# A change to a kernel

A Trainium2 kernel in raw Bass. Each change is traced through the code before it is run; then its result is given, and at the end why.

## The inputs

From the reference program:

~~~python
D_MODEL = 2048
BATCH = 1
SEQ = 256
DEPTH = 1
ATTN_WIDTH = D_MODEL // 2
ATTN_HEAD_DIM = 128
N_ATTN_HEADS = ATTN_WIDTH // ATTN_HEAD_DIM
SSM_WIDTH = D_MODEL - ATTN_WIDTH
SSM_HEAD_DIM = 64
N_SSM_HEADS = SSM_WIDTH // SSM_HEAD_DIM
N_SSM_GROUPS = 2
SSM_HEADS_PER_GROUP = N_SSM_HEADS // N_SSM_GROUPS
D_STATE = 128
SSM_CONV = 4
SSM_CHUNK = 256
SSM_CONV_CH = SSM_WIDTH + 2 * N_SSM_GROUPS * D_STATE
MOBA_BLOCK = 256
MOBA_TOPK = 3
MOBA_Q_CHUNK = 32
REL_BUCKETS = 32
REL_MAX_DIST = 128
FFN_DIM = 5632
FFN_CONV = 3
IN_COLS = 3 * ATTN_WIDTH + 2 * SSM_WIDTH + 2 * N_SSM_GROUPS * D_STATE + N_SSM_HEADS
EPS = 1e-6
GRID_W = 64
MEM_LEN = 256
NA_HEADS = 8
NA_HEAD_DIM = 128
NA_WIDTH = NA_HEADS * NA_HEAD_DIM
NA_ROWS_MAX = 8
NA_COLS = 16
MLA_HEADS = 8
MLA_Q_RANK = 512
MLA_KV_RANK = 256
MLA_NOPE_DIM = 128
MLA_ROPE_DIM = 64
MLA_V_DIM = 128
MLA_QK_DIM = MLA_NOPE_DIM + MLA_ROPE_DIM
MLA_WIDTH = MLA_HEADS * MLA_V_DIM
ROPE_THETA = 10000.0
Q_BLOCK = 128
X_HEADS = 4
def setup_inputs(seed=0):
    out = dict(first_inputs(seed))
    for name, value in second_inputs(seed + 1).items():
        if name != "x":
            out[name + "_2"] = value
    return out
def setup_inputs(seed=0):
    import zlib
    import numpy as np
    out = dict(_drawn_inputs(seed))
    spreads = {}
    factors = {'norm_mix_g': 2.761,
     'conv_ssm_b': 8.0,
     'd_skip': 4.111,
     'ssm_norm_g': 3.47,
     'norm_ffn_g': 3.278,
     'conv_ffn_b': 8.0,
     'ln_mix_2': 2.926,
     'q_norm_2': 8.0,
     'kv_norm_2': 4.916,
     'na_out_norm_2': 5.122,
     'mla_out_norm_2': 5.479,
     'ln_mem_2': 8.0,
     'mem_norm_2': 8.0,
     'ln_ffn_2': 5.037,
     'final_norm_2': 2.789}
    for name, (base, spread) in spreads.items():
        noise = np.random.default_rng([zlib.crc32(name.encode()), seed]).standard_normal(out[name].shape)
        drawn = base * np.exp(spread * noise) if base else spread * noise
        out[name] = __import__('jax').numpy.asarray(drawn.astype(out[name].dtype))
    for name, factor in factors.items():
        out[name] = (out[name] * factor).astype(out[name].dtype)
    return out
~~~

## The kernel

This version passes the check below. Parts that the changes do not touch are left out, as marked.

~~~python
from contextlib import ExitStack
import numpy as np
import concourse.bass as bass
from concourse import mybir
F32 = mybir.dt.float32
F32R = mybir.dt.float32r
I32 = mybir.dt.int32
ALU = mybir.AluOpType
ACT = mybir.ActivationFunctionType
AX_X = mybir.AxisListType.X
P = 128
D = 2048
S = 256
FF = 5632
FC = FF // P
EPS = 1e-6
MASKED = -3.0e38
TILE = 2048
HALF = TILE // 2
RAW = 4
SLOTS = 4
HD = 128
NH = 8
XH = 4
STATE_HEADS = 16
REL = 512
NA_W = 127
GRID = 64
STREAM = [("xk", 16), ("xv", 16), ("xs", 8), ("dt", 1), ("bz", 12), ("qkv", 24), ("wb", 8), ("wa", 8), ("up", 88), ("down", 44),
          ("win2", 32), ("uq", 3), ("ukv", 2), ("wa2", 8), ("wb2", 8), ("xq", 16), ("xo", 16), ("gu", 88),
          ("down2", 44)]
T0, _t = {}, 0
for _name, _n in STREAM:
    T0[_name] = _t
    _t += _n
TILES = _t
H0 = {k: 2 * v for k, v in T0.items()}
GROUPS = [("msum", 1), ("xk", 4), ("xv", 4), ("xs", 2), ("dt", 1), ("bz", 3), ("qkv", 6), ("wb", 4), ("wa", 4), ("up", 22), ("down", 2),
          ("wc", 2), ("wq", 1), ("krot", 1), ("wk", 5), ("uq", 3), ("rot", 1), ("ukv", 4), ("wa2", 4),
          ("wb2", 4), ("xq", 4), ("xo", 4), ("gu", 22), ("down2", 2)]
G0, _g = {}, 0
for _name, _n in GROUPS:
    G0[_name] = _g
    _g += _n
ADA_ORDER = [1, 0, 2, 4, 3, 5]
ADA_PSUM = 7
ADA_RINGS = [(80, [13312, 14336, 8192, 9216]), (112, [13312, 14336, 0, 1024]), (140, [13312, 14336, 10240, 15360]),
             (160, [13312, 14336, 6144, 7168]), (192, [13312, 14336])]
ADA_AT, ADA_TURN, ADA_LAST, ADA_SEM = [], [], [], []
_count, _user, _n = [0] * 4, [None] * 4, 0
for _end, _places in ADA_RINGS:
    for _k in range(_end - _n):
        _i = _k % len(_places)
        _count[_i] += 1
        ADA_AT.append(_places[_i])
        ADA_TURN.append(_count[_i])
        ADA_LAST.append(_user[_i])
        ADA_SEM.append(_i)
        _user[_i] = _n + _k
    _n = _end
ADA_Z, ADA_Q, ADA_X = 80, 112, 140
VEC = [("c", 16), ("b_ada", 96), ("mix_g", 16), ("attn_g", 8), ("ssm_g", 8), ("cs_w", 48),
       ("cs_b", 12), ("dskip", 8), ("ffn_g", 16), ("cf_b", 88), ("cf_w", 264),
       ("fin_g", 16), ("lnmix_g", 16), ("q_g", 4), ("kv_g", 2), ("na_g", 8), ("mla_g", 8),
       ("lnmem_g", 16), ("mem_g", 16), ("lnffn_g", 16), ("dtb", 16), ("alog", 16)]
V0, _v = {}, 0
for _name, _n in VEC:
    V0[_name] = _v
    _v += _n
NVEC = _v
CONST = [("tri", 256), ("after", 128), ("ident", 128), ("cos", 256), ("sin", 256), ("rot", 128),
         ("window", 64)]
C0, _c = {}, 0
for _name, _n in CONST:
    C0[_name] = _c
    _c += _n
NCONST = _c
SPLITS = [("mem", 4, 1), ("mix", 4, 1), ("moba", 2, 0), ("mixs", 2, 0), ("moba2", 6, 0), ("lnmix", 4, 1),
          ("qkv", 2, 1), ("na", 8, 0), ("mla", 8, 0), ("lnmem", 4, 1), ("xo", 4, 0), ("lnffn", 4, 1)]
# ... lines 80 to 90 left out
K0 = {"mem": 0, "mix": 4, "ffn": 8, "lnmix": 12, "qkv": 20, "lnmem": 22, "lnffn": 26}
NORM = {_n: _i + 1 for _i, _n in enumerate(["mem", "mix", "mixs", "moba", "ffn", "lnmix", "qkv", "na", "mla",
# ... lines 93 to 100 left out
def ssm_until(h):
    return H0["qkv"] + 6 + 26 * h // 16
def moba_until(i):
    if i < 8:
        return H0["qkv"] + 40 + i + 1
    return H0["wb"] + 12 * (i - 7) // 8
# ... lines 107 to 112 left out
def block_program(nc, stream, ada, xT, memT, vecs, consts, onehot, relb, rpb_dram, fin_row, out, rel_small,
                  rel_dram, k_dram, v_dram):
    ctx = ExitStack()
    with ctx:
# ... lines 117 to 160 left out
        ps = ctx.enter_context(nc.psum_tensor("ps", [P, 8, 512], F32))
# ... lines 162 to 204 left out
        half_used = sem("half_used")
        evac = [sem("evac0"), sem("evac1")]
# ... lines 207 to 209 left out
        dve_step = sem("dve_step")
# ... lines 211 to 215 left out
        rel_ps, rel_row = sem("rel_ps"), sem("rel_row")
# ... lines 217 to 271 left out
        def _(sp):
# ... lines 273 to 304 left out
            for t in range(4, T0["up"]):
# ... lines 306 to 336 left out
            stream_tiles(165, T0["down"] + 6)
            stream_tiles(T0["down"] + 6, T0["win2"])
# ... lines 339 to 368 left out
        def _(act):
# ... lines 370 to 445 left out
            for q in range(4):
# ... lines 447 to 450 left out
                operand("mem", q, 4 * q, 0)
# ... lines 452 to 455 left out
            def spill_out(g, dst):
                G = G0["xk"] + g
# ... lines 458 to 475 left out
            for h in range(2, 64):
# ... lines 477 to 492 left out
                if h in (44, 50, 57):
                    g = (44, 50, 57).index(h)
                    group_done(40 + 8 * g)
                    G = G0["xv"] + g
# ... lines 497 to 511 left out
            G = G0["xv"] + 3
# ... lines 513 to 521 left out
            hx, hb, hq = H0["xs"], H0["bz"], H0["qkv"]
# ... lines 523 to 527 left out
            for j in range(4):
                his(hx + 4 + 2 * j, 2)
# ... lines 530 to 533 left out
            his(hx + 12, 1)
            conv_silu(G0["xs"], xs_r[:, 0:4, :], 0)
            his(hx + 13, 8)
            half_out(4)
            conv_silu(G0["xs"] + 1, xs_r[:, 4:8, :], 1)
            his(hb + 3, 9)
            conv_silu(G0["bz"], bc_r[:, :, :], 0)
# ... lines 541 to 543 left out
            his(hb + 12, 5)
            half_out(5)
            his(hb + 17, 2)
            for j in range(2):
                group_done(hb + 16 + 8 * j)
                G = G0["bz"] + 1 + j
# ... lines 550 to 552 left out
                if j == 0:
                    his(hb + 19, 8)
# ... lines 555 to 557 left out
            def qkv_out(g):
                G = G0["qkv"] + g
# ... lines 560 to 571 left out
            def beside(a, b):
                for h in range(a, b):
                    hi(None, h + 3)
                    if h + 1 == H0["wb"]:
                        mixs_high(1)
                    if h + 2 == H0["wb"]:
                        mixs_high(0)
                    if h < H0["wb"] and (h + 1 - hq) % 8 == 0:
                        qkv_out((h - hq) // 8)
            def segment_in(h):
                if h >= 2:
                    act.wait_ge(seg_summed, h - 1)
                r, tri = seg_in[:, h % 2, :], const("tri")
                act.activation(r[:, 0:S], tri, ACT.Copy, scale=dts[:, 11, h:h + 1])
                act.activation(r[:, S:S + P], tri[:, 0:P], ACT.Copy, scale=dts[:, 11, 16 + h:17 + h])\
                   .then_inc(seg_ready, 1)
            beside(hq, hq + 4)
            for tt in range(2):
                for hf in range(2):
                    act.wait_ge(xt_ready, 2 * tt + hf + 1)
                    act.copy(xtok(tt, hf * 512, 512), ps[:, 4 + 2 * tt + hf, :]).then_inc(xt_copied, 1)
            act.wait_ge(dts_ready, 1)
            segment_in(0)
            segment_in(1)
            beside(hq + 4, ssm_until(0))
            for h in range(STATE_HEADS):
                act.wait_ge(seg_summed, h + 1)
                e = ps[:, 6 + h % 2, 0:384]
                act.activation(e, e, ACT.Exp).then_inc(decay_ready, 1)
                if h + 2 < STATE_HEADS:
                    segment_in(h + 2)
                beside(ssm_until(h), ssm_until(h + 1))
            act.wait_ge(y_ready, STATE_HEADS)
            act.wait_ge(scr_stored, 80)
            load_bias(0, "moba", 0)
            load_bias(1, "moba", 1)
            for q in range(2):
                act.wait_ge(y_done, 4 * q + 4)
                act.activation(xs_r[:, 4 * q:4 * q + 4, :], z_r[:, 4 * q:4 * q + 4, :], ACT.Square).then_inc(zsq_ready, 1)
            beside(ssm_until(STATE_HEADS), moba_until(-1))
            def moba_operand(u):
# ... lines 613 to 621 stand in the diff
                    moba_operand(u - 1)
            moba_operand(7)
            beside(moba_until(15), H0["wa"])
            def residual_ready(name):
                def wait(q):
                    if name in ("down", "down2") and q >= 2:
                        act.wait_ge(evac_b, 2 * (name == "down2") + q - 1)
                    else:
                        G = G0[name] + q
                        act.wait_ge(evac[G % 2], G // 2 + 1)
                return wait
            ha, hu = H0["wa"], H0["up"]
            his(ha + 3, 1)
            for q in range(3):
                his(ha + 4 + 4 * q, 4)
                residual_ready("wa")(q)
                square2(K0["ffn"] + q, res_quad(q))
            his(ha + 16, 4)
            k = K0["ffn"] + 3
            act.wait_ge(sq2_done, k - 1)
            for p in range(2):
                act.wait_ge(last_res, p + 1)
                act.activation(sq2(k)[:, 2 * p:2 * p + 2, :], res_quad(3)[:, 2 * p:2 * p + 2, :], ACT.Square)\
                   .then_inc(sq2_ready if p else last_sq, 1)
            for p in range(8):
                act.wait_ge(fs_ready, p + 1)
                act.wait_ge(half_used, hu)
                for j in range(2):
                    c = 2 * p + j
                    ins = act.activation(a_hi[:, c, :], ffn_pair(p)[:, j, :], ACT.Identity, bias=mod[:, 4, c:c + 1])
                ins.then_inc(fh_ready, 1)
            his(hu + 4, 4)
            def ffn_silu(par, G, i=None):
                act.wait_ge(evac[G % 2], G // 2 + 1 if i is None else i + (G // 2 + 1))
                act.activation(conv[:, par, 0:2, :], conv[:, par, 0:2, :], ACT.Silu).then_inc(silu_ready, 1)
            def hidden_high(name, n):
                if name == "down":
# ... lines 659 to 670 left out
            def down(name, between):
# ... lines 672 to 676 left out
            def second_sums(name, g, i=None):
                halves = H0[name] + 8 * g + 8
                act.wait_ge(half_used, halves if i is None else i * 16 + halves)
                taken = g - 1 if name == "up" else 22 + g - 3
# ... lines 681 to 683 left out
            his(H0["up"] + 8, 4)
            second_sums("up", 0)
            his(H0["up"] + 12, 2)
            ffn_silu(0, G0["up"])
            his(H0["up"] + 14, 2)
            with act.Fori(0, 10) as i:
                for p in range(2):
                    his(H0["up"] + 16 + 8 * p, 4, h=i * 16)
                    second_sums("up", 1 + p, i)
                    his(H0["up"] + 20 + 8 * p, 2, h=i * 16)
                    ffn_silu((1 + p) % 2, G0["up"] + 1 + p, i)
                    his(H0["up"] + 22 + 8 * p, 2, h=i * 16)
            down_head("down")
            second_sums("up", 21)
            ffn_silu(1, G0["up"] + 21)
# ... lines 699 to 703 left out
            def fin_operand(q, free):
                residual_ready("down")(q)
# ... lines 706 to 709 left out
                act.wait_ge(sq2_ready, K0["lnmix"] + 2 * q + 1)
                gained(res_quad(q), res_quad(q), lambda j: col("fin_g", 4 * q + j)).then_inc(fg_ready, 1)
                act.wait_ge(fg_ready, q + 1)
                square2(K0["lnmix"] + 2 * q + 1, res_quad(q))
            def fin_between(n):
                if n in (14, 17):
                    q = (n - 14) // 3
                    fin_operand(q, H0["down"])
                    fin_squares(q)
            down("down", fin_between)
            hw2, hu2 = H0["win2"], H0["uq"]
            his(hw2, 4)
            fin_operand(2, H0["down"] + 84)
            fin_operand(3, H0["down"] + 88)
            his(hw2 + 4, 2)
            fin_squares(2)
            his(hw2 + 6, 1)
            fin_squares(3)
            his(hw2 + 7, 11)
            def win2_evacuated(g):
                G = win2_group(g)
                act.wait_ge(evac[G % 2], G // 2 + 1)
            t_qkv = tmp_before("qkv")
            win2_evacuated(0)
            square2(K0["qkv"], ckv_r[:, 0:4, :])
            act.wait_ge(sq2_ready, K0["qkv"] + 1)
            gained(ckv_r[:, 0:4, :], ckv_r[:, 0:4, :], lambda j: col("q_g", j)).then_inc(tmp_ready, 1)
            his(hw2 + 18, 6)
            win2_evacuated(1)
            square2(K0["qkv"] + 1, ckv_r[:, 4:6, :], 2)
            act.wait_ge(sq2_ready, K0["qkv"] + 2)
            gained(ckv_r[:, 4:6, :], ckv_r[:, 4:6, :], lambda j: col("kv_g", j), 2).then_inc(tmp_ready, 1)
            his(hw2 + 24, 16)
            act.wait_ge(sq2_done, K0["qkv"] + 2)
# ... lines 744 to 753 stand in the diff
                    act.copy(a_hi[:, 8:12, :], ckv_r[:, 0:4, :]).then_inc(ah_ready, 1)
                if i == 3:
                    act.wait_ge(tmp_ready, t_qkv + 2)
                    act.wait_ge(half_used, hw2 + 59)
                    act.copy(a_hi[:, 12:14, :], ckv_r[:, 4:6, :]).then_inc(ah_ready, 1)
                if i in (14, 15):
                    j = i - 14
                    G = G0["ukv"] + 2 + j
                    group_done(H0["ukv"] + 3 + j)
                    if j == 0:
                        act.wait_ge(tok_ready, 3)
                    for t in range(2):
                        ins = act.activation(v2_r[:, t, 512 * j:512 * j + 512], acc_tok(G)[:, t, :], ACT.Copy,
                                             scale=tok(1, t))
                    ins.then_inc(evac[G % 2], 1)
            def late_operand(u):
                h = u - 8
                head_operand(u, q_r[:, h, :] if h < 8 else qn_r[:, h - 8, :], h, head_gain(h),
# ... lines 772 to 781 stand in the diff
            late_operand(23)
            hb2, hx = H0["wb2"], H0["xq"]
            his(hb2 + 5, 2)
            act.wait_ge(r_ready, NORM["mla"])
            act.wait_ge(al_ready, al_before("mla") + 8)
            for j in range(4):
                act.dma_start(kx_r[:, 4 * j:4 * j + 4, :], k_dram[j].rearrange("p (c t) -> p c t", t=S))\
                   .then_inc(reload_done, 16)
                act.dma_start(vx_r[:, :, 512 * j:512 * j + 512], v_dram[j].rearrange("p (t n) -> p t n", t=2))\
                   .then_inc(reload_done, 16)
            def operand_of(name, q, from_, free, gain):
                residual_ready(from_)(q)
                with_gain(name, q, lambda j: col(gain, 4 * q + j))
                operand(name, q, 4 * q, free)
            his(hb2 + 7, 3)
            operand_of("lnmem", 0, "wb2", hb2, "lnmem_g")
            square2(K0["lnmem"], res_quad(0))
            his(hb2 + 10, 4)
            operand_of("lnmem", 1, "wb2", hb2, "lnmem_g")
            square2(K0["lnmem"] + 1, res_quad(1))
            his(hb2 + 14, 6)
            for q in range(2, 4):
                operand_of("lnmem", q, "wb2", hx, "lnmem_g")
            his(hx + 4, 2)
            square2(K0["lnmem"] + 2, res_quad(2))
            his(hx + 6, 1)
            square2(K0["lnmem"] + 3, res_quad(3))
            his(hx + 7, 4)
            def exp_x(u):
                act.wait_ge(max_ready, u + 1)
                for qt in range(2):
                    ins = act.activation(prob[:, u % 2, qt * S:(qt + 1) * S], ps[:, 4, qt * S:(qt + 1) * S],
                                         ACT.Exp, bias=small[:, 4 * (u % 2) + qt:4 * (u % 2) + qt + 1],
                                         scale=512 ** -0.5,
# ... lines 816 to 820 left out
            def xo_high(q, src):
                act.wait_ge(half_used, hx + 26 + 2 * q)
                act.copy(a_hi[:, 4 * q:4 * q + 4, :], src).then_inc(ah_ready, 1)
            for x in range(4):
                h0 = hx + 8 * x + 8
# ... lines 826 to 916 left out
            down("down2", fin2_between)
# ... lines 918 to 925 left out
        def _(pe):
# ... lines 927 to 999 left out
                    pe.wait_ge(evac[G % 2], G // 2)
                wait_half(h)
                if al is not None and s % 2 == 0:
                    al_quad(al + s // 2 + 1)
                if kind == "T":
                    half_T(h, acc(G), c0 + 2 * s, s == 0, s == per - 1)
                else:
                    half_N(h, acc_tok(G), c0 + 2 * s, s == 0, s == per - 1)
            def ada_sum(s, bank=7, at=0):
                pe.wait_ge(acc_out, min(2 * s + 2, ADA_PSUM))
                if 2 * s + 2 > ADA_PSUM:
                    pe.wait_ge(ada_used, 32 * (s + 1))
                if s:
                    pe.wait_ge(mod_ready, s)
                for c in range(16):
                    mm = pe.matmul(ps[:, bank, at + c:at + c + 1], ada_acc[:, c * P:(c + 1) * P], ones[:, 0:1],
                                   start=True, stop=True, skip_group_check=True)
                mm.then_inc(ada_summed, 1)
            def row_sums(name, *sums_):
                pe.wait_ge(r_ready, NORM[name])
                for o, parts in sums_:
                    for k, r in enumerate(parts):
                        mm = pe.matmul(o, ones[:, :], r, start=k == 0, stop=k == len(parts) - 1,
                                       skip_group_check=True)
                mm.then_inc(r_summed, 1)
            def transposed(src, o):
                for t in range(2):
                    mm = pe.transpose(o[:, t * P:(t + 1) * P], src[:, t * P:(t + 1) * P], ident)
                mm.then_inc(tok_ps, 1)
            ident = const("ident")
            pe.wait_ge(ones_ready, 1)
            pe.wait_ge(rel_landed, 32)
            pe.matmul(ps[0:8, 1, 0:S], tab_rel, tab_hot[:, 0:S],
                      start=True, stop=True).then_inc(rel_ps, 1)
# ... lines 1034 to 1040 stand in the diff
                    pe.wait_ge(s_const, 16)
                    pe.wait_ge(acc_out, 2)
                    row_sums("mix", (ps[:, 6, 0:S], early4))
                    pe.wait_ge(row_ready, 1)
                    transposed(row_c, ps[:, 7, S:2 * S])
                    ada_sum(0)
                if n == 60:
                    ada_sum(1)
                if n < 32:
                    half_of("T", "xk", n, al=al_before("mem") if n < 8 else None)
                else:
                    half_of("N", "xv", n - 32)
            groups("T", "xs", 0, 2, al=al_before("mix"))
            G, h = G0["dt"], H0["dt"]
            pe.wait_ge(evac[G % 2], G // 2)
            wait_half(h)
            wait_half(h + 1)
            o = acc_tok(G)[0:16, 0, 0:S]
            for k in range(16):
                w = slice(k * 16, (k + 1) * 16)
                pe.matmul(o, w_hi[:, h % 4, w], a_hi[:, k, :], start=k == 0, stop=False, skip_group_check=True)
                pe.matmul(o, w_hi[:, h % 4, w], a_lo[:, k, :], start=False, stop=False, skip_group_check=True)
                mm = pe.matmul(o, w_lo[:, h % SLOTS, w], a_hi[:, k, :], start=False, stop=k == 15,
                               skip_group_check=True)
            mm.then_inc(half_used, 2)
            def turn_steps():
                pe.wait_ge(dt_copied, 1)
                for t in range(2):
                    mm = pe.transpose(acc_tok(G0["dt"])[:, 1, 16 * t:16 * t + 16], dt_row[:, t * P:(t + 1) * P],
                                      ident[0:16, 0:16])
                mm.then_inc(dt_turned, 1)
            for n in range(24):
                if n == 3:
                    turn_steps()
                if n == 16:
                    ada_sum(2)
                half_of("T", "bz", n)
            def beside(a, b):
                for h in range(a, b):
                    n = h - H0["qkv"]
                    if n < 48:
                        half_of("T" if n < 32 else "N", "qkv", n)
                    else:
                        half_of("T", "wb", n - 48, 4, 8, al_before("mixs") if n < 52 else None)
            hq = H0["qkv"]
            beside(hq, hq + 4)
# ... lines 1087 to 1095 left out
            beside(hq + 4, hq + 5)
# ... lines 1097 to 1130 left out
            beside(hq + 5, ssm_until(0))
            segment(0)
            for h in range(STATE_HEADS):
                if h + 1 < STATE_HEADS:
                    segment(h + 1)
                beside(ssm_until(h), ssm_until(h + 1))
# ... lines 1137 to 1142 left out
            beside(ssm_until(STATE_HEADS), hq + 36)
            row_sums("mixs", (ps[:, 6, 0:S], [early(0)]), (ps[:, 6, S:2 * S], [early(1)]))
            beside(hq + 36, hq + 38)
# ... lines 1146 to 1177 left out
            def values(u):
                h = u % 8
                pe.wait_ge(pt_copied, u + 1)
                G = (G0["qkv"] + 4 if u < 8 else win2_group(6) if u < 16 else G0["ukv"] + 2) + h // 4
# ... lines 1182 to 1189 left out
            for g in range(2, 4):
                G = G0["qkv"] + g
                pe.wait_ge(evac[G % 2], G // 2 + 1)
            scores(0)
            beside(hq + 38, moba_until(-1))
            pe.wait_ge(y_scaled, 2)
            for u in range(8):
                if u < 7:
                    scores(u + 1)
                beside(moba_until(2 * u - 1), moba_until(2 * u))
                turn(u)
                beside(moba_until(2 * u), moba_until(2 * u + 1))
# ... lines 1202 to 1204 left out
            beside(moba_until(15), moba_until(15) + 3)
            pe.wait_ge(exp_done, 8)
            row_sums("moba", (ps[:, 5, 0:S], [early(0)]))
            beside(moba_until(15) + 3, H0["wa"])
            for n in range(16):
                if n < 4:
                    al_quad(moba_at(2 * n + 1) + 1)
                half_of("T", "wa", n, 4, 0)
# ... lines 1213 to 1226 left out
            for n in range(8):
                pe.wait_ge(fl_ready, n + 1)
                wait_half(H0["up"] + n)
                half_two(H0["up"] + n, 0, 2 * n, n == 0, n == 7)
            group_two("up", 1)
            with pe.Fori(0, 9) as i:
                for g in range(2, 4):
                    group_two("up", g, i)
            group_two("up", 20)
            for s in range(8):
                wait_half(H0["up"] + 168 + s)
                if s == 0:
                    G = G0["up"] + 21
                    pe.wait_ge(evac[G % 2], G // 2)
                if s == 6:
                    G = G0["up"] + 20
                    pe.wait_ge(evac[G % 2], G // 2 + 1)
                    ada_sum(5, 0)
                half_two(H0["up"] + 168 + s, 21, 2 * s, s == 0, s == 7)
            def down(name, hs0):
# ... lines 1247 to 1249 left out
                def step(half, n, i, first, last):
# ... lines 1251 to 1253 left out
                    for s in range(4):
# ... lines 1255 to 1257 left out
                        if first and s == 0 and half == 0 and name == "down":
                            pe.wait_ge(mod_ready, len(ADA_ORDER))
                        if first and kp == 0 and half == 1 and name == "down":
                            pe.wait_ge(evac[sets[cg]], (G + cg) // 2 + 1)
                        wait_half(base_n + s, i, 8)
                        if name == "down":
# ... lines 1264 to 1273 left out
            down("down", 0)
# ... lines 1275 to 1298 left out
            row_sums("lnmix", (ps[:, 4, 0:S], four), (ps[:, 5, 0:S], four2))
# ... lines 1300 to 1310 left out
            row_sums("qkv", (ps[:, 6, 0:S], [part(0)]), (ps[:, 6, S:2 * S], [part(1)]))
# ... lines 1312 to 1317 left out
            def side(i):
                for h in BESIDE2[i]:
                    if h == "rot":
                        G = G0["uq"]
                        pe.wait_ge(evac[G % 2], G // 2 + 1)
                        rotate("rot", G0["rot"], range(4))
                    elif h < H0["uq"]:
                        win2_half(h - H0["win2"])
                    elif h < H0["ukv"]:
                        n = h - H0["uq"]
                        G, s = G0["uq"] + n // 2, n % 2
                        if s == 0:
                            pe.wait_ge(evac[G % 2], G // 2)
                        wait_half(h)
                        if n == 0:
                            al_quad(al_before("qkv") + 1)
                        half_T(h, acc(G), 8 + 2 * s, s == 0, s == 1)
                    elif h < H0["wa2"]:
                        n = h - H0["ukv"]
                        G = G0["ukv"] + n
                        pe.wait_ge(evac[G % 2], G // 2)
                        wait_half(h)
                        if n == 0:
                            al_quad(al_before("qkv") + 2)
                        if n < 2:
                            half_T(h, acc(G), 12, True, True)
                        else:
                            half_N(h, acc_tok(G), 12, True, True)
                    elif h < H0["wb2"]:
                        mix_half("wa2", "na", h - H0["wa2"], 0)
                    else:
                        mix_half("wb2", "mla", h - H0["wb2"], 8)
# ... lines 1350 to 1362 left out
            for u in range(8, 24):
                if u < 23:
                    scores(u + 1)
                if u == 18:
                    bank_free(u)
                    row_sums("na", (ps[:, 6, S:2 * S], [part(0)]))
                side(2 * (u - 8))
# ... lines 1370 to 1372 left out
                side(2 * (u - 8) + 1)
# ... lines 1374 to 1379 left out
            row_sums("mla", (ps[:, 5, 0:S], [part(0)]))
# ... lines 1381 to 1419 left out
            row_sums("lnmem", (ps[:, 4, 0:S], four))
# ... lines 1421 to 1441 left out
            row_sums("lnffn", (ps[:, 4, 0:S], four))
# ... lines 1443 to 1467 left out
            down("down2", 22)
        @block.vector
        def _(dve):
# ... lines 1471 to 1496 left out
            def ada_rows(until):
                for n in range(rows_done[0], until):
                    ada_row(n)
                rows_done[0] = max(rows_done[0], until)
# ... lines 1501 to 1534 left out
            def parts_ready(k):
                dve.wait_ge(sq2_done, k + 1)
                dve.engine_nop().then_inc(r_ready, 1)
# ... lines 1538 to 1610 left out
                                                       in1=r[:, j, :], op0=ALU.mult, op1=ALU.add)
                ins.then_inc(signal, 1)
            def hidden_low(hs0, n):
                dve.wait_ge(hs_ready, hs0 + n + 1)
                quad, a = n % 11, (n % 2) * 4
                dve.tensor_tensor(a_lo[:, a:a + 4, :], hidden[:, 4 * quad:4 * quad + 4, :],
                                  a_hi[:, a:a + 4, :].bitcast(F32), ALU.subtract).then_inc(hl_ready, 1)
            def down(name, hs0, residual_of, between):
                for n in range(2, 22):
                    if n == 12:
                        for c in range(2):
                            G = G0[name] + c
                            residual_of(c, H0[name] + 42 + 2 * c, evac[G % 2])
                    hidden_low(hs0, n)
                    between(n)
                for c in range(2):
                    residual_of(2 + c, H0[name] + 86 + 2 * c, evac_b)
            def convolve(dst, src, w, b, taps, signal, extra=None):
                for c in range(4):
                    link(dve.tensor_scalar(dst[:, c, :], src[:, c, :], w(c, taps - 1), b(c), ALU.mult,
                                           ALU.add))
                for shift in range(1, taps):
                    settle(extra)
                    for c in range(4):
                        ins = dve.scalar_tensor_tensor(out=dst[:, c, shift:S], in0=src[:, c, 0:S - shift],
                                                       scalar=w(c, taps - 1 - shift),
                                                       in1=dst[:, c, shift:S], op0=ALU.mult, op1=ALU.add)
                        if shift < taps - 1:
                            link(ins)
                ins.then_inc(signal, 1)
            def conv_ssm(name, g, j, par):
                G = G0[name] + g
                dve.wait_ge(half_used, H0[name] + 8 * g + 8)
                if j == 2:
# ... lines 1645 to 1650 stand in the diff
            dve.wait_ge(c_ready, 1)
            for q in range(4):
                low_of_ring("mem", q, 4 * q)
            add_up(0, early(0))
            add_up(1, early(1))
            ada_rows(2)
            dve.wait_ge(rel_ps, 1)
            settle()
            dve.tensor_copy(tab_row[:, 0:S], ps[0:8, 1, 0:S]).then_inc(rel_row, 1)
            add_up(2, early(2))
# ... lines 1661 to 1671 stand in the diff
                    means("mix", (ps[:, 6, 0:S], D))
                    root(ps[:, 6, 0:S], ps[:, 6, S:2 * S], row_a)
                    ada_rows(46)
                ada_mod(s)
                if s == 0:
                    tok_copy(0, 1)
            for h in range(7, 64):
                if h % 8 == 0 and h <= 32:
                    g = h // 8 - 1
                    G = G0["xk"] + g
                    if g >= 2:
                        dve.wait_ge(spill[g % 2], 16)
                    st = stage(g).rearrange("p (c t) -> p c t", t=S)
                    out_rows(st, G, row_c, h)
                if h in (30, 32, 34, 36):
                    q = (h - 30) // 2
                    add_up(K0["mix"] + q, early(q))
                    if q == 3:
                        parts_ready(7)
                if h == 40:
                    boundary(0)
                if h == 60:
                    boundary(1)
                ada_rows(rows_by(h))
                if h in (45, 48):
                    q = (45, 48).index(h)
                    token_scaled("mix", q, q + 1)
                if h == 62:
                    low_of_ring("mix", 0, 0)
                    token_scaled("mix", 2, 3)
            low_of_ring("mix", 1, 4)
            token_scaled("mix", 3, 4)
            low_of_ring("mix", 2, 8)
            low_of_ring("mix", 3, 12)
            hx, hb, hq, hw, ha = H0["xs"], H0["bz"], H0["qkv"], H0["wb"], H0["wa"]
# ... lines 1707 to 1715 stand in the diff
            dve.tensor_copy(dt_row, acc_tok(G)[0:16, 0, 0:S]).then_inc(dt_copied, 1)
            rows_to(hb + 3)
            dve.wait_ge(dt_turned, 1)
            for t in range(2):
                ins = dve.tensor_tensor(dts[:, 0, 16 * t:16 * t + 16], acc_tok(G)[:, 1, 16 * t:16 * t + 16],
                                        col("dtb", 0, 16), ALU.add)
            ins.then_inc(evac[G % 2], 1)
# ... lines 1723 to 1729 stand in the diff
            e, s_, z2, p_ = dts[:, 2, :], dts[:, 6, :], dts[:, 7, :], dts[:, 8, :]
            dve.wait_ge(dt_exp, 1)
            link(dve.tensor_scalar(dts[:, 4, :], e, 2.0, None, ALU.add))
            link(dve.tensor_scalar(dts[:, 9, :], dts[:, 0, :], 0.0, None, ALU.max))
            settle()
            link(dve.reciprocal(dts[:, 5, :], dts[:, 4, :]))
            settle()
            link(dve.tensor_tensor(s_, e, dts[:, 5, :], ALU.mult))
            settle()
            link(dve.tensor_tensor(z2, s_, s_, ALU.mult))
            settle()
            link(dve.tensor_scalar(p_, z2, 1.0 / 15, None, ALU.mult))
            for k in (13, 11, 9, 7, 5, 3):
                settle()
                link(dve.scalar_tensor_tensor(out=p_, in0=p_, scalar=1.0 / k, in1=z2, op0=ALU.add,
                                              op1=ALU.mult))
            settle()
            link(dve.scalar_tensor_tensor(out=p_, in0=p_, scalar=1.0, in1=s_, op0=ALU.add, op1=ALU.mult))
            settle()
            link(dve.scalar_tensor_tensor(out=dts[:, 10, :], in0=p_, scalar=2.0, in1=dts[:, 9, :],
                                          op0=ALU.mult, op1=ALU.add))
            settle()
            for t in range(2):
                ins = dve.scalar_tensor_tensor(out=dts[:, 11, 16 * t:16 * t + 16],
                                               in0=dts[:, 10, 16 * t:16 * t + 16], scalar=-1.0,
                                               in1=dts[:, 3, 0:16], op0=ALU.mult, op1=ALU.mult)
            ins.then_inc(dts_ready, 1)
            dve.wait_ge(dts_ready, 1)
            rows_to(hb + 23)
            tri = const("tri")
            dve.wait_ge(gram_ready, 2)
            for g in range(2):
                dve.tensor_tensor(gram[:, g, 0:S], ps[:, 4 + g, 0:S], tri, ALU.mult)
                ins = dve.tensor_tensor(gram[:, g, S:S + P], ps[:, 4 + g, S:S + P], tri[:, 0:P], ALU.mult)
# ... lines 1764 to 1781 left out
            for h in range(STATE_HEADS):
# ... lines 1783 to 1787 left out
                rows_to(ssm_until(h + 1))
# ... lines 1789 to 1794 left out
            dve.engine_nop().then_inc(r_ready, 1)
# ... lines 1796 to 1800 left out
                g = c // 4
                ins = dve.scalar_tensor_tensor(out=z_r[:, c, :], in0=z_r[:, c, :], scalar=col("ssm_g", c),
                                               in1=ps[:, 7, g * S:(g + 1) * S], op0=ALU.mult, op1=ALU.mult)
                if c % 4 == 3:
                    ins.then_inc(y_scaled, 1)
            def moba_low(u):
                head_low(u, u, col("attn_g", u), moba_at(u) + 1)
            def mixs_low(q):
                low("mixs", q, 8 + 4 * q, z_r[:, 4 * q:4 * q + 4, :])
            def residual_part(name, q, gate):
                G = G0[name] + q
                residual(q, acc(G), H0[name] + 4 * q + 4, evac[G % 2], gate)
            front(0)
            back(0)
            for u in range(8):
                if u < 7:
                    front(u + 1)
                    back(u + 1)
                if u == 3:
                    mixs_low(0)
                if u == 5:
                    residual_part("wb", 0, 2)
                if u == 7:
                    residual_part("wb", 1, 2)
                rows_to(moba_until(2 * u))
                if u == 3:
                    mixs_low(1)
                if u:
                    moba_low(u - 1)
            moba_low(7)
            heads_sum(8, q_r, early(0))
            residual_part("wb", 2, 2)
            v = ps[:, 5, 0:S]
            means("moba", (v, 1024))
# ... lines 1835 to 1840 stand in the diff
                for j in range(a, b):
                    o = acc(G)[:, j, :]
                    ins = dve.scalar_tensor_tensor(out=o, in0=o, scalar=mod[:, 2, 4 * q + j:4 * q + j + 1],
                                                   in1=row_b, op0=ALU.mult, op1=ALU.mult)
                link(ins)
                settle()
                return dve.tensor_tensor(res_quad(q)[:, a:b, :], acc(G)[:, a:b, :], res_quad(q)[:, a:b, :], ALU.add)
            for q in range(3):
                G = G0["wa"] + q
                wa_out(q, 0, 4).then_inc(evac[G % 2], 1)
                rows_to(ha + 4 * q + 4)
                if q:
                    add_up(K0["ffn"] + q - 1, early(q - 1))
            add_up(K0["ffn"] + 2, early(2))
            parts_ready(10)
            G = G0["wa"] + 3
            wa_out(3, 0, 2).then_inc(last_res, 1)
            link(wa_out(3, 2, 4))
            settle()
            dve.engine_nop().then_inc(last_res, 1)
            dve.engine_nop().then_inc(evac[G % 2], 1)
            v = ps[:, 4, 0:S]
            means("ffn", (v, D))
            dve.engine_nop().then_inc(sq2_done, 1)
            root(v, ps[:, 4, S:2 * S], row_a)
            ada_mod(4)
            def ffn_scaled(p):
                for j in range(2):
                    c = 2 * p + j
                    ins = dve.scalar_tensor_tensor(out=ffn_pair(p)[:, j, :], in0=res[:, c, :], scalar=mod[:, 3, c:c + 1],
                                                   in1=row_a, op0=ALU.mult, op1=ALU.mult)
                ins.then_inc(fs_ready, 1)
            def ffn_low(p):
                dve.wait_ge(fh_ready, p + 1)
# ... lines 1875 to 1892 left out
            def up_conv(g, i=None, extra=None):
                G = G0["up"] + g
# ... lines 1895 to 1920 left out
            hu = H0["up"]
# ... lines 1922 to 1973 left out
            down("down", 0, gated_out, fin_between)
# ... lines 1975 to 1999 left out
            add_up(K0["qkv"], part(0))
            add_up(K0["qkv"] + 1, part(1), n=2)
# ... lines 2002 to 2019 left out
            means("qkv", (ps[:, 6, 0:S], 512), (ps[:, 6, S:2 * S], 256))
            root(ps[:, 6, :], ps[:, 5, :], rstd[:, S:3 * S])
            dve.engine_nop().then_inc(row_ready, 1)
# ... lines 2023 to 2031 left out
            hq2, hk2, ha2, hb2, hx = H0["uq"], H0["ukv"], H0["wa2"], H0["wb2"], H0["xq"]
# ... lines 2033 to 2035 left out
            def side(i):
                if i == 2:
                    low("qkv", 0, 8, ckv_r[:, 0:4, :])
                if i == 3:
                    dve.wait_ge(ah_ready, al_before("qkv") + 2)
                    dve.tensor_tensor(a_lo[:, 12:14, :], ckv_r[:, 4:6, :], a_hi[:, 12:14, :].bitcast(F32),
                                      ALU.subtract).then_inc(al_ready, 1)
                if i == 8:
                    out_rows(ckv_r[:, 0:4, :], G0["uq"], row_b, hq2 + 2)
                if i == 9:
                    out_rows(qn_r[:, 0:4, :], G0["uq"] + 1, row_b, hq2 + 4)
                if i == 10:
                    out_rows(qn_r[:, 4:8, :], G0["uq"] + 2, row_b, hq2 + 6)
                if i == 11:
                    rotated(2, G0["rot"], 4)
                if i == 12:
                    out_rows(kn_r[:, 0:4, :], G0["ukv"], row_c, hk2 + 1)
                if i == 13:
                    out_rows(kn_r[:, 4:8, :], G0["ukv"] + 1, row_c, hk2 + 2)
                    turned_by(2, 4, 0, 4)
                if i == 20:
                    mix_out("wa2", 0, row_a)
                if i == 22:
                    mix_out("wa2", 1, row_a)
                if i == 26:
                    mix_out("wa2", 2, row_a)
                if i == 30:
                    mix_out("wa2", 3, row_a)
# ... lines 2064 to 2070 left out
            for u in range(8, 24):
# ... lines 2072 to 2074 left out
                side(2 * (u - 8))
                side(2 * (u - 8) + 1)
# ... lines 2077 to 2084 left out
                if u == 17:
# ... lines 2086 to 2089 left out
                    dve.engine_nop().then_inc(row_ready, 1)
# ... lines 2091 to 2112 left out
            for x in range(4):
                u = 24 + x
                out_rows(qx_r[:, 4 * x:4 * x + 4, :], G0["xq"] + x, row_c, hx + 8 * x + 8)
# ... lines 2116 to 2144 left out
            dve.engine_nop().then_inc(row_ready, 1)
# ... lines 2146 to 2194 left out
            down("down2", 22, token_out, with_gain_row)
# ... lines 2196 to 2201 left out
            dve.engine_nop().then_inc(fin_ready, 1)
# ... lines 2203 to 2216 left out
    both = np.stack([gate.reshape(k, -1, 256), value.reshape(k, -1, 256)], axis=2)
# ... lines 2218 to 2223 left out
    after = (p[:, None] > p[None, :]).astype(np.float32)
# ... lines 2225 to 2246 left out
def _layout(a):
# ... lines 2248 to 2258 left out
    up = a["w_up"][0]
    stream = np.concatenate([
        _tiles(a["w_xk_2"][0]), _tiles(a["w_xv_2"][0]), _tiles(w_in[:, 3072:4096]), dt[None],
        _tiles(np.concatenate([w_in[:, 5120:5632], w_in[:, 4096:5120]], axis=1)), _tiles(w_in[:, 0:3072]),
        _tiles(a["w_out"][0][1024:]), _tiles(a["w_out"][0][:1024]), _tiles(_pairs(up[:, :FF], up[:, FF:])), _down_tiles(a["w_down"][0]),
# ... lines 2264 to 2307 left out
~~~

## The check

Each version is built for the chip and then run in the instruction-level simulator with its race detector on. The run must end, and the outputs must be finite and agree with the reference within bounds. A version can fail by a data race, a semaphore race, a deadlock, NaN or inf, wrong values, a read of memory that it has not written, or a refusal by the build. The simulator fills memory that was never written with NaN and refuses most reads of bytes that still belong to an earlier tile.

## Change 1, to the kernel above

~~~diff
--- before.py
+++ after.py
@@ -613,9 +613,9 @@
                 head_operand(u, q_r[:, u, :], u, col("attn_g", u), hq + 41 + u // 2)
             exp_head(0)
             for u in range(8):
+                beside(moba_until(2 * u - 1), moba_until(2 * u))
                 if u < 7:
                     exp_head(u + 1)
-                beside(moba_until(2 * u - 1), moba_until(2 * u))
                 copies(u)
                 beside(moba_until(2 * u), moba_until(2 * u + 1))
                 if u:
@@ -744,10 +744,11 @@
             load_bias(8, "na", 0)
             load_bias(9, "na", 1)
             his(hw2 + 40, 19)
-            def side(i):
+            def side_his(i):
                 for h in BESIDE2[i]:
                     if h != "rot":
                         hi(None, h + 3)
+            def side(i):
                 if i == 2:
                     act.wait_ge(tmp_ready, t_qkv + 1)
                     act.wait_ge(half_used, hw2 + 58)
@@ -772,10 +773,12 @@
                              hw2 + 61 + h // 2 if h < 8 else H0["wa2"])
             exp_head(8)
             for u in range(8, 24):
+                side_his(2 * (u - 8))
                 if u < 23:
                     exp_head(u + 1)
                 side(2 * (u - 8))
                 copies(u)
+                side_his(2 * (u - 8) + 1)
                 side(2 * (u - 8) + 1)
                 if u > 8:
                     late_operand(u - 1)
@@ -1034,7 +1037,7 @@
             early4 = [early(k) for k in range(4)]
             for n in range(64):
                 if n == 7:
-                    row_sums("mem", (ps[:, 0, 0:S], early4))
+                    row_sums("mem", (ps[:, 7, 0:S], early4))
                 if n == 8:
                     pe.wait_ge(rel_row, 1)
                 if n == 40:
@@ -1645,6 +1648,8 @@
                     dve.wait_ge(silu_ready, 1)
                 convolve(conv[:, par], acc(G), lambda c, t: col("cs_w", 4 * (4 * j + c) + t),
                          lambda c: col("cs_b", 4 * j + c), 4, evac[G % 2])
+            G = G0["msum"]
+            dve.engine_nop().then_inc(evac[G % 2], 1)
             link(dve.memset(tab_row[:, S:REL], MASKED))
             dve.wait_ge(s_vec, 16)
             dve.tensor_tensor(fin_ln, col("fin_g", 0, 16), col("lnmix_g", 0, 16), ALU.mult)
@@ -1661,11 +1666,9 @@
             add_up(3, early(3))
             parts_ready(3)
             ada_rows(4)
-            v, u = ps[:, 0, 0:S], ps[:, 0, S:2 * S]
+            v, u = ps[:, 7, 0:S], ps[:, 7, S:2 * S]
             means("mem", (v, D))
             root(v, u, row_c)
-            G = G0["msum"]
-            dve.engine_nop().then_inc(evac[G % 2], 1)
             dve.engine_nop().then_inc(row_ready, 1)
             def boundary(s):
                 if s == 0:
@@ -1707,9 +1710,9 @@
             def rows_to(h):
                 ada_rows(rows_by(h))
             dve.wait_ge(s_const, 16)
-            rows_to(hx + 7)
+            rows_to(hx + 5)
             conv_ssm("xs", 0, 0, 0)
-            rows_to(hx + 15)
+            rows_to(hx + 11)
             conv_ssm("xs", 1, 1, 1)
             G = G0["dt"]
             dve.wait_ge(half_used, H0["dt"] + 2)
@@ -1723,7 +1726,7 @@
             dve.wait_ge(evac[G % 2], G // 2 + 1)
             dve.scalar_tensor_tensor(out=dts[:, 1, :], in0=dts[:, 0, :], scalar=-1.0, in1=dts[:, 0, :],
                                      op0=ALU.mult, op1=ALU.min).then_inc(dt_done, 1)
-            rows_to(hb + 7)
+            rows_to(hb + 5)
             conv_ssm("bz", 0, 2, 0)
             rows_to(hb + 15)
             ada_mod(2)
@@ -1835,6 +1838,7 @@
             root(v, ps[:, 5, S:2 * S], row_b)
             dve.engine_nop().then_inc(row_ready, 1)
             residual_part("wb", 3, 2)
+            ada_rows(156)
             def wa_out(q, a, b):
                 G = G0["wa"] + q
                 dve.wait_ge(half_used, ha + 4 * q + 4)
~~~

### Trace

1. The diff, hunk by hunk.
   - ACT, MoBA loop: the first `beside` moves ahead of `exp_head(u + 1)`. It touches `w_hi` slots, `half_used`, and what `exp_head` signals.
   - ACT, late loop: `side` splits into `side_his` and `side`. The even `side_his` now runs before `exp_head(u + 1)`.
   - PE: the "mem" row sums move from bank 0 to `ps[:, 7, 0:S]`.
   - DVE: the `msum` increment of `evac[0]` moves to the start; `v, u` move to bank 7.
   - DVE: `rows_to` targets become hx+5, hx+11 and hb+5 (were hx+7, hx+15, hb+7).
   - DVE: `ada_rows(156)` is added before `wa_out`.

2. Constants. H0: xs 64, dt 80, bz 82, qkv 106, wb 154, wa 170, up 186. G0: msum 0, xk 1, xv 5, xs 9, dt 11, bz 12, qkv 15, wb 21, wa 25.

3. Does `exp_head(u + 1)` behind `beside` close a cycle? `hi(None, h + 3)` fills a slot of the four (`h % 4`), so the half four earlier, h−1, must be used. ACT at trip u needs at most half `moba_until(2u)-2`. PE reaches that no later than its own first `beside` of trip u, just after `scores(u + 1)`. ACT has already issued `exp_head(u)` by then.
   - u=0: until(-1)=146, until(0)=147, so hi(149) needs half 145. No dependence on exp 1.
   - u=3: `beside(152, 153)` includes `mixs_high(0)`, since h+2 = 154. Its own body is omitted; the `y_scaled` increments it consumes come before the DVE loop. `mixs_low(0)` comes after `back(4)`, but it consumes the high part rather than feeding it.
   - u=5: until(9)=157, until(10)=158, so hi(160) needs half 156. That half needs `mixs_low(1)`, which DVE issues in its trip 3, long before exp 6.
   - u=6: `beside(160, 161)` issues hi(163) and needs half 159, in wb group 1 (G=22). That group waits for the evacuation of G=20, which is `qkv_out(5)` at h=153 in ACT's own trip 3.
   - wb group 2 (G=23) waits for G=21, released by `residual_part("wb", 0, 2)` in DVE trip 5, after `back(6)`. ACT first needs half 162 at u=7, with `exp_head(6)` and `exp_head(7)` issued. No cycle is visible.

4. Tiles arriving for those moved highs. At u=0, highs 148 and 149 share one tile, and 148 was already demanded before. At u=6, 162 and 163 share one. At u=5 a new tile (160) is demanded before `exp_head(6)`, while DVE's rows stand at `rows_by(155)`. The loader's interleaving and `rows_by` are omitted, so this cannot be closed entirely; the ring of four rows and the slower row rate there leave some room.

5. Late loop. Could an even `side_his(i)` wait for a PE half that needs DVE's `side(i)` of the same trip? The printed evacuations give the spacing: uq 0 at i=8, uq 1 at 9, uq 2 at 10, rot at 11, ukv 0 and 1 at 12 and 13. The groups alternate two accumulator sets, so uq 2 needs the i=8 release, ukv 0 the i=10 one. Those belong to the previous trip, whose exponential ACT has issued. ACT releases ukv 2 at i=14 and ukv 3 at i=15. wa2 0 and wa2 1 are released at i=20 and 22, for groups 2 and 3. `BESIDE2` is omitted, so exact halves are unseen. The odd `side_his` keeps its old place right before `side`, and the copies at i=2 and i=3 keep their `half_used` waits.

6. The early `evac[0]` increment. It now lets PE begin G=2 (xk group 1, n=8), which waits `evac[0] >= 1`, before the mem sums are read. Bank 0 no longer holds those sums. Does bank 1 still hold the `rel_ps` result? PE has `pe.wait_ge(rel_row, 1)` at n=8, and `rel_row` is raised by the `tensor_copy` that reads `ps[0:8, 1, 0:S]`. That closes it. The count stays one per group: G=0 now, then G=2 and G=4 from `out_rows`.

7. Is bank 7 free at n=7? The candidates are `ada_sum`, `transposed` and the ada accumulators. `ada_sum(0)` and `transposed(row_c, ps[:, 7, S:2 * S])` run at n=40 behind `pe.wait_ge(row_ready, 1)`. DVE raises that after `root(v, u, row_c)`, so both the sum and the scratch half are finished.
   The accumulators: `ADA_PSUM = 7` and ring ends at 80 and 112 = 7·16 indicate halves of 16 rows. `means("mem", ...)` follows `ada_rows(4)`, so half 0 is live. Bank 7 receives `ada_sum(0)` while `ada_rows(46)` builds half 2, and `ada_sum(2)` during half 6. The even halves therefore appear to avoid bank 7. `pe.wait_ge(acc_out, 2)` before the bank 6 sums fits odd halves in the upper pair. Half 0 is even, and half 1 starts at row 16, after the mem reads on DVE; the body of `root`, with the waits that have to settle those reads, is omitted. The Trainium skill page on PSUM makes a collision a matter of two engines in one bank and quadrant; here PE writes bank 7 and DVE reads it after the sums' `r_summed`, with the consumer's wait in `means` omitted but unchanged.

8. Shorter `rows_to`. Does ACT's half 4 copy hang? ACT issues `his(hx + 13, 8)`, up to high 84, before `half_out(4)`. DVE with fewer rows waits for `half_used` 72, 80, then 82 (dt). The dt halves need highs 80 and 81, which precede `half_out(4)`. PE's dt group needs `evac[1] >= 5`, the last being xs 0, and bz 0 needs `evac[0] >= 6`, ending with xs 1; DVE releases both. Row 80 then comes with `rows_to(hb + 3)`. Its next wait, `dt_turned`, needs halves up to 84, and the highs for those are issued.

9. Does the loader stall on the row ring? DVE now waits for dt with rows only to `rows_by(75)`. A ring of four accepts rows about four further. The loader is omitted, so the margin is not seen. For hx+5 the gap is two halves and for hb+5 likewise, so they are looser.

10. `ada_rows(156)`. It follows `residual_part("wb", 3, 2)`, so half 169 is used and both sets are free. PE can proceed through wa groups 0 and 1, and ACT has `his(ha + 3, 1)` and `his(ha + 4, 4)` available without DVE's `wa_out`. Tiles can therefore run on and bring row 155. Rows 140 to 159 cycle through four places that DVE itself frees. Later `rows_to` calls are harmless, because `rows_done` takes a maximum.

11. Weighing. No printed line shows an unordered access or a certain cycle. The riskiest new access is the mem sum in bank 7, closed by `pe.wait_ge(row_ready, 1)` at n=40, with bank 1 closed by `rel_row`. The remaining doubt is a deadlock through the row ring around dt. The forecast is that the version passes.

Verdict before the run: it passes the check (chance of passing: 72 in 100).

### Result

The version passed the check. It also gave the right result on a Trainium2 chip.

## Why change 1 passed

A near version failed with a data race:

~~~text
PsumBankConflict: PSUM bank conflict (core 0): DVE READ(ps) and the earlier PE WRITE(ps) both use PSUM bank 1, partitions 0-31, and nothing orders them: the earlier instruction is PE instruction #121 and engine DVE is only synchronized with PE instructions through #25.
Prior Instruction I-4199 :  PE Matmult out=[dt.float32@ps_set+768:[[4096, 128], [1, 256]]] in=[dt.float32r@a_both_set+4608:[[8192, 128], [1, 256]], dt.float32r@w_lo_set+896:[[4096, 128], [1, 128]]] start_tensor_calc=False stop_tensor_calc=False tile_size=(128, 128) tile_position=(0, 0)  update:S[half_used]++1
[cut]
~~~

From that version to this one:

~~~diff
--- before.py
+++ after.py
@@ -36,5 +36,5 @@
 TILES = _t
 H0 = {k: 2 * v for k, v in T0.items()}
-GROUPS = [("xk", 4), ("xv", 4), ("xs", 2), ("dt", 1), ("bz", 3), ("qkv", 6), ("wb", 4), ("wa", 4), ("up", 22), ("down", 2),
+GROUPS = [("msum", 1), ("xk", 4), ("xv", 4), ("xs", 2), ("dt", 1), ("bz", 3), ("qkv", 6), ("wb", 4), ("wa", 4), ("up", 22), ("down", 2),
           ("wc", 2), ("wq", 1), ("krot", 1), ("wk", 5), ("uq", 3), ("rot", 1), ("ukv", 4), ("wa2", 4),
           ("wb2", 4), ("xq", 4), ("xo", 4), ("gu", 22), ("down2", 2)]
@@ -1649,4 +1649,6 @@
                 convolve(conv[:, par], acc(G), lambda c, t: col("cs_w", 4 * (4 * j + c) + t),
                          lambda c: col("cs_b", 4 * j + c), 4, evac[G % 2])
+            G = G0["msum"]
+            dve.engine_nop().then_inc(evac[G % 2], 1)
             link(dve.memset(tab_row[:, S:REL], MASKED))
             dve.wait_ge(s_vec, 16)
~~~

The easiest place to break is bank 1. `pe.matmul(ps[0:8, 1, 0:S], tab_rel, tab_hot[:, 0:S],` leaves a result there, DVE reads it with `dve.tensor_copy(tab_row[:, 0:S], ps[0:8, 1, 0:S])`, and PE waits for `rel_row` only at `if n == 8:`.

Halves 0 to 7 must therefore stay out of bank 1. `("msum", 1)` does that: it makes xk group 0 G=1, so it uses the other accumulator set. Group 1, at n=8, is G=2 and returns to the first set behind the wait. The early `dve.engine_nop().then_inc(evac[G % 2], 1)` supplies the `evac[0] >= 1` that G=2 needs. The mem sums and their scratch sit in bank 7, out of that group's way.

Without those lines the near version numbered xk group 0 as G=0. Its message shows a matmul at offset 768 of `ps`, which is bank 1, column 256, updating `half_used`. DVE knew of PE only through #25. The DVE read is likely the `tensor_copy` of columns 0 to 255. The bytes differ, but the message names bank 1, partitions 0-31, and the Trainium skill's PSUM page makes bank and quadrant the unit of a collision.

The trace in hindsight. The forecast was right. Step 6 came nearest the deciding place: it closed n=8 with `rel_row`. It never asked where halves 0 to 7 write, which is what the near version got wrong; G=1 for xk group 0 was listed in step 2 but not used for this. Step 7 closed bank 7 at n=40 with `row_ready`; its claim about even accumulator halves was inferred from `ADA_PSUM` and the ring ends. Steps 4, 5, 8, 9 and 10 rested partly on unprinted lines (`rows_by`, `BESIDE2`, the loader). The pass settles their deadlock doubts for this version, not the size of the margin around dt.

To carry over. When a result in PSUM is moved or a placeholder group changes group parity, list which bank each accumulation group writes before the wait that protects an earlier result in that bank. Compare by bank and quadrant, not by column, and recount the evacuation semaphore from the placeholder's increment.
